# A change to a kernel

A Trainium2 kernel in raw Bass. Each change is traced through the code before it is run; then its result is given, and at the end why.

## The inputs

From the reference program:

~~~python
D_MODEL = 1024
BATCH = 1
SEQ = 512
DEPTH = 2
MLA_HEADS = 8
QK_NOPE_DIM = 64
QK_ROPE_DIM = 32
V_HEAD_DIM = 64
Q_LORA_RANK = 384
KV_LORA_RANK = 256
ROPE_THETA = 10000.0
Q_BLOCK = 128
MLA_WIDTH = MLA_HEADS * V_HEAD_DIM
POOL_WINDOWS = (2, 4, 8, 16)
POOL_GROUP_DIM = 64
POOL_WIDTH = len(POOL_WINDOWS) * POOL_GROUP_DIM
SG_HEADS = 4
SG_HEAD_DIM = 64
SG_WIDTH = SG_HEADS * SG_HEAD_DIM
SG_CHUNK = 128
D_MIX = MLA_WIDTH + POOL_WIDTH + SG_WIDTH
IN_COLS = Q_LORA_RANK + KV_LORA_RANK + QK_ROPE_DIM + POOL_WIDTH + 2 * SG_WIDTH
D_FF = -(-(8 * D_MODEL) // (3 * 256)) * 256
EPS = 1e-6
DEPTH_2 = 1
RET_HEADS = 4
RET_V_DIM = D_MODEL // 2 // RET_HEADS
RET_QK_DIM = RET_V_DIM // 2
RET_CHUNK = 128
ATT_HEAD_DIM = 64
ATT_HEADS = D_MODEL // 2 // ATT_HEAD_DIM
DILATED_CONFIGS = ((128, 1), (512, 4), (2048, 16))
N_EXPERTS = 16
EC_CAPACITY_FACTOR = 2
D_FF_EXPERT = 2048
RET_QK_W = RET_HEADS * RET_QK_DIM
RET_V_W = RET_HEADS * RET_V_DIM
MIX_WIDTH = RET_V_W + ATT_W
def setup_inputs(seed=0):
    out = dict(first_inputs(seed))
    for name, value in second_inputs(seed + 1).items():
        if name != "x":
            out[name + "_2"] = value
    return out
def setup_inputs(seed=0):
    import zlib
    import numpy as np
    out = dict(_drawn_inputs(seed))
    spreads = {}
    factors = {'q_norm': 2.809,
     'kv_norm': 2.76,
     'g_pre_mix_2': 4.912,
     'g_post_mix_2': 5.14,
     'g_post_ffn_2': 8.0}
    for name, (base, spread) in spreads.items():
        noise = np.random.default_rng([zlib.crc32(name.encode()), seed]).standard_normal(out[name].shape)
        drawn = base * np.exp(spread * noise) if base else spread * noise
        out[name] = __import__('jax').numpy.asarray(drawn.astype(out[name].dtype))
    for name, factor in factors.items():
        out[name] = (out[name] * factor).astype(out[name].dtype)
    return out
~~~

## The kernel

This version passes the check below. Parts that the changes do not touch are left out, as marked.

~~~python
from contextlib import ExitStack
import concourse.bass as bass
from concourse import mybir
F32 = mybir.dt.float32
F32R = mybir.dt.float32r
I32 = mybir.dt.int32
ALU = mybir.AluOpType
ACT = mybir.ActivationFunctionType
AX = mybir.AxisListType
P = 128
S = 512
TC = S // P
D = 1024
DK = D // P
BANK = 512
EPS = 1e-6
GN_EPS = 1e-5
LAYERS = 2
# ... lines 19 to 22 left out
ATT_SCALE = float(QK) ** -0.5
# ... lines 24 to 29 left out
GROUPS = 2
# ... lines 31 to 34 left out
N_FFN = 26
DOWN_TILES = -(-FG // 2)
GROUP_TILES = 2 * FG + 2 * DOWN_TILES
# ... lines 38 to 43 left out
ADA_TILES = 6 * D // (2 * P)
ADA_PER_GROUP = ADA_TILES // (LAYERS * GROUPS)
G_MIX, G_FFN, G_Q, G_KV, G_PS = 0, DK, 2 * DK, 2 * DK + QC, 2 * DK + QC + KVC
N_GAIN = G_PS + 2
PR_BS = N_GAIN + (N_GAIN % 2)
# ... lines 49 to 52 left out
C_ID, C_ONE, C_ROT, C_FREQ = 0, P, 2 * P, 2 * P + ROPE
# ... lines 54 to 56 left out
C_EPS = C_I2 + 64
C_GEPS = C_EPS + 1
N_CONST = C_GEPS + 1
RET_HEADS, RET_QK, RET_V = 4, 64, 128
DIL_HEADS, DIL_DIM = 8, 64
# ... lines 62 to 65 left out
EXPERTS, CAPACITY, D_EXP = 16, 2 * S // 16, 2048
# ... lines 67 to 69 left out
P2_PRE, P2_POST, P2_FPRE, P2_FPOST = 0, DK, 2 * DK, 3 * DK
P2_B = 4 * DK
P2_LOGIT = P2_B + 6 * DK
N_P2 = P2_LOGIT + 2 * RET_HEADS
SHIFT_M, SCALE_M, GATE_M, SHIFT_F, SCALE_F, GATE_F = (j * DK for j in range(6))
MT = 2 * D
E_TILES = 24
RAW_RING, SPLIT_RING = 6, 3
HALF_F = D_EXP // 2
X_LOADED = 5
X_PER_LAYER = 2 * TC * (1 + GROUPS)
# ... lines 81 to 84 left out
MAGIC = 12582912.0
PI_IN = 3.1415925
def build(nc, A):
    ctx = ExitStack()
    with ctx:
        def sb(name, shape, dt=F32, where=None):
# ... lines 91 to 101 stand in the diff
            "h_split lg_exp aff_done affT thr_d thr_bc ge_done pre_done moe_hi moe_lo moe_used y_out "
            "gate_out up_out gate_t up_t sc_done sc_add sgT sg_ready silu_m hf_m hhi hlo g2_ready gg_ready "
            "gat_done gat_out x_turned x_done acc_zero moe_free fin_ss fin_out "
        ).split()
        names += [f"moe_in{i}" for i in range(RAW_RING)]
        sem = {n: ctx.enter_context(nc.semaphore(n)) for n in names}
        bank = [ctx.enter_context(nc.psum_tensor(f"bank{i}", [P, BANK], F32)) for i in range(8)]
        const = sb("const", [P, N_CONST])
        ident, ones = const[:, C_ID:C_ID + P], const[:, C_ONE:C_ONE + P]
        x = sb("x", [P, TC, D])
# ... lines 112 to 114 left out
        junk = sb("junk", [P, D])
        stats = sb("stats", [P, 64])
        mods = sb("mods", [P, 6 * DK])
        p2 = sb("p2", [P, N_P2])
        b1 = ExitStack()
        param = sb("param", [P, N_PARAM], where=b1)
        trig = sb("trig", [P, 2, S], where=b1)
        ada = sb("ada", [P, 2, D], where=b1)
        angles = sb("angles", [P, 2, S], where=b1)
        cbc = sb("cbc", [P, D], where=b1)
        ada_sum = sb("ada_sum", [P, 2 * ADA_PER_GROUP], where=b1)
# ... lines 126 to 128 left out
        xn = sb("xn", [P, TC * D], where=b1)
# ... lines 130 to 144 left out
        rows = sb("rows", [P, 2, D])
        with ExitStack() as b2:
# ... lines 147 to 149 left out
            rvt = sb("rvt", [P, TC, S], where=b2)
# ... lines 151 to 161 left out
        with ExitStack() as b3:
            moe_raw = [sb(f"mraw{i}", [P, MT], where=b3) for i in range(RAW_RING - 1)] + [raw_t]
            h_hi = [sb(f"h_hi{i}", [P, D], F32R, where=b3) for i in range(TC)]
            h_lo = [sb(f"h_lo{i}", [P, D], F32R, where=b3) for i in range(TC - 1)]
            acc = sb("acc", [P, TC, D], where=b3)
            moe_hi = [whi_t] + [sb(f"mhi{i}", [P, MT], F32R, where=b3) for i in range(SPLIT_RING - 1)]
            asb = sb("asb", [P, 2, HALF_F], where=b3)
# ... lines 169 to 173 left out
            aff = sb("aff", [P, TC, EXPERTS], where=b3)
            affe = sb("affe", [P, (EXPERTS + 1) * TC], where=b3)
            slots = sb("slots", [P, (EXPERTS + 1) * TC], where=b3)
# ... lines 177 to 183 left out
        ysb, gathered = rows[:, 0, :], junk
        hn = [asb[:, 0, :], asb[:, 1, :], ysb, junk[:, :]]
        wr = hf[:, 0:DK * EXPERTS].rearrange("p (k e) -> p k e", e=EXPERTS)
        rt_s = sgl[:, :].rearrange("p (r i e) -> p r i e", i=TC, e=EXPERTS)
        offset = rt_s[:, 6:8]
        hTf = acc[:, :, :].rearrange("p i d -> p (i d)").rearrange("p (k t) -> p k t", t=S)
# ... lines 190 to 196 stand in the diff
        prob2 = [prob2_t[:, r, :] for r in range(2)]
        probT2 = [prob2_t[:, 2 + r, :] for r in range(2)]
        delta, lnm = rel[:, 0:REL], rel[:, REL:2 * REL]
        bst = gn[:, 0:6 * TC].rearrange("p (i s) -> p i s", s=6)
        mv = gn[:, 6 * TC:8 * TC].rearrange("p (i s) -> p i s", s=2)
# ... lines 202 to 207 left out
        OPENING, LAST = -1, EXPERTS - 1
        def is_round(e, which):
            return type(e) is int and e == which
# ... lines 211 to 224 left out
        def rel_cols(i):
            return slice(REL0 - i * P, REL0 - i * P + S)
# ... lines 227 to 259 left out
        def _(sp):
            sp.dma_start(x[:, :, :], A["x"].rearrange("b (i p) d -> p (b i) d", p=P)).then_inc(sem["x_in"], 16)
            sp.dma_start(const[:, :], A["const"]).then_inc(sem["const_in"], 16)
# ... lines 263 to 297 left out
            for i in range(TC):
                sp.wait_ge(sem["fin_out"], i + 1)
# ... lines 300 to 302 left out
        def _(act):
# ... lines 304 to 311 left out
            def squares(half, updates):
                for i in range(TC):
                    act.drain()
                    act.wait_ge(sem["x_upd"], updates + i + 1)
                    last = nc.scalar.activation(junk[:, 0:BANK], x[:, i, half * BANK:(half + 1) * BANK], ACT.Square,
                                                accum_out=stats[:, 24 * half + i:24 * half + i + 1])
                return last
            def norm_root(nn, updates):
                nc.scalar.activation(stats[:, 60:61], const[:, C_EPS:C_EPS + 1], ACT.Sqrt)
                squares(1, updates).then_inc(sem["nss"], 1)
                act.wait_ge(sem["nsum"], nn + 1)
                nc.scalar.activation(stats[:, 4:8], stats[:, 28:32], ACT.Sqrt, scale=1.0 / D,
                                     bias=const[:, C_EPS:C_EPS + 1]).then_inc(sem["nrt"], 1)
            def norm_hi(nn, g0):
                for k in range(DK):
                    act.wait_ge(sem["tr_done"], nn * DK + k + 1)
                    nc.scalar.activation(hTh[:, k, :], bank[4 + k % 4][:, :], ACT.Copy, scale=gain(g0 + k))\
                        .then_inc(sem["hn_hi"], 1)
# ... lines 330 to 332 left out
            nc.scalar.activation(cbc[:, :], cbc[:, :], ACT.Silu).then_inc(sem["silu_c"], 1)
            split(0, 0, 0)
            with act.Fori(0, LAYERS) as l:
                norm_root(l * 2, l * X_PER_LAYER + X_LOADED - TC)
# ... lines 337 to 342 left out
                for i in range(TC):
                    nc.scalar.activation(vz[:, i, :], bank[i][:, 0:SG_WIDTH], ACT.Gelu_apprx_tanh).then_inc(sem["v_out"], 1)
                for n in range(N_POOL, N_UQ):
                    c = n - N_POOL
                    b = bank[4 + c % 4]
                    split(l, 0, n + 1)
# ... lines 349 to 356 stand in the diff
                                             bias=const[:, C_EPS:C_EPS + 1]).then_inc(sem["rt_done"], 1)
                        nc.scalar.activation(rbc[:, 1, :], bank[1][:, :], ACT.Sqrt, scale=1.0 / KV_LORA,
                                             bias=const[:, C_EPS:C_EPS + 1]).then_inc(sem["rt_done"], 1)
                        act.wait_ge(sem["vss_done"], l + 1)
                        nc.scalar.activation(vstat[:, 1, :], vstat[:, 0, :], ACT.Sqrt, scale=1.0 / SG_DIM,
                                             bias=const[:, C_EPS:C_EPS + 1]).then_inc(sem["rt_done"], 1)
# ... lines 363 to 365 left out
                    elif n < N_KR:
                        nc.scalar.activation(craw[:, n - N_Q, :], b[:, :], ACT.Copy)
                        nc.scalar.activation(csq[:, n - N_Q, :], b[:, :], ACT.Square).then_inc(sem["proj_out"], 1)
# ... lines 369 to 373 left out
                for c in range(QC + KVC):
                    nc.scalar.activation(ch[:, c, :], craw[:, c, :], ACT.Copy, scale=gain(G_Q + c)).then_inc(sem["c_hi"], 1)
                for c in range(2):
                    act.wait_ge(sem["pmm_done"], l * 2 + c + 1)
                    nc.scalar.activation(hTh[:, 4 + c, :], bank[2 + c][:, :], ACT.Copy, scale=gain(G_PS + c))\
# ... lines 379 to 397 left out
                for it in range(HEADS * TC + 1):
                    if it < HEADS * TC:
# ... lines 400 to 402 left out
                        nc.scalar.activation(prob[it % 2], bank[it % 2][:, :], ACT.Exp, bias=astat[:, 1, it:it + 1],
                                             scale=ATT_SCALE, accum_out=astat[:, 2, it:it + 1]).then_inc(sem["p_done"], 1)
# ... lines 405 to 421 left out
                with act.Fori(0, GROUPS) as g:
                    for j in range(FG):
# ... lines 424 to 428 left out
                        act.wait_ge(sem["fr_done"], (l * GROUPS + g) * FG + j + 1)
# ... lines 430 to 440 left out
            def copy2(out, in_, name, **kw):
                nc.scalar.activation(out, in_, kw.pop("func", ACT.Copy), **kw).then_inc(sem[name], 1)
# ... lines 443 to 450 left out
            squares(1, LAYERS * X_PER_LAYER + X_LOADED - TC).then_inc(sem["nss"], 1)
            act.wait_ge(sem["nsum"], 5)
            nc.scalar.activation(stats[:, 4:8], stats[:, 28:32], ACT.Sqrt, scale=1.0 / D,
                                 bias=const[:, C_EPS:C_EPS + 1]).then_inc(sem["nrt"], 1)
            for i in range(TC):
                act.drain()
                act.wait_ge(sem["y_ready"], i + 1)
                last = nc.scalar.activation(junk[:, :], xh4[:, i, :], ACT.Square, accum_out=stats[:, 32 + i:33 + i])
            last.then_inc(sem["nss"], 1)
            act.wait_ge(sem["nsum"], 6)
            nc.scalar.activation(stats[:, 40:44], stats[:, 36:40], ACT.Sqrt, scale=1.0 / D,
                                 bias=const[:, C_EPS:C_EPS + 1]).then_inc(sem["nrt"], 1)
            act.wait_ge(sem["params_in"], 16 * (LAYERS + 1))
            for k in range(DK):
                act.wait_ge(sem["tmb"], k + 1)
                copy2(hTh[:, k, :], sm[:, k % 2, :], "hib")
                if k < 4:
                    act.wait_ge(sem["rows_done"], k // 2 + 1)
# ... lines 469 to 476 left out
            act.wait_ge(sem["sg_in"], 1)
# ... lines 478 to 484 left out
            for n in range(Q2["wo"]):
                split2(n + 1)
                f = by_feature(n)
                if f is not None:
                    used2(n)
                    dst = rqk[:, f, :] if f < 4 else aqk[:, f - 4, :]
                    scale = 1.0 if f < 2 or f >= 8 else RET_QK ** -0.5 if f < 4 else DIL_DIM ** -0.5
# ... lines 492 to 508 left out
            for it in range(DIL_HEADS * TC + 1):
                if it < DIL_HEADS * TC:
# ... lines 511 to 513 left out
                    copy2(prob2[it % 2], sm[:, it % 2, :], "p2_done", func=ACT.Exp, bias=ast2[:, 1, it:it + 1],
                          accum_out=ast2[:, 2, it:it + 1])
# ... lines 516 to 524 left out
            for half in range(2):
# ... lines 526 to 530 left out
                for i in range(TC):
                    act.drain()
                    last = nc.scalar.activation(junk[:, 0:BANK], bank[4 * half + i][:, :], ACT.Square,
                                                accum_out=st2[:, 4 * half + i:4 * half + i + 1])
# ... lines 535 to 543 left out
            nc.scalar.activation(stats[:, 4:8], stats[:, 0:4], ACT.Sqrt, scale=1.0 / D,
                                 bias=const[:, C_EPS:C_EPS + 1]).then_inc(sem["nrt"], 1)
            expert_tile_hi(OPENING, NEXT0)
            expert_tile_hi(OPENING, NEXT0 + 1)
            for k in range(DK):
                act.wait_ge(sem["hT_done"], k + 1)
                copy2(hTf[:, k, :], bank[k % 4][:, :], "hT_out", func=ACT.Identity, scale=mods[:, SCALE_F + k:SCALE_F + k + 1],
                      bias=mods[:, SHIFT_F + k:SHIFT_F + k + 1])
# ... lines 552 to 587 left out
            def expert_hi(e):
                this, ahead = not is_round(e, OPENING), not is_round(e, LAST)
                for n in range(0 if this else NEXT0, E_TILES):
# ... lines 591 to 599 left out
                    elif n == 6:
                        evac(asb[:, 0, :], 0, "gate_out", round_tile(e, 4)[1])
                    elif n == 10:
                        evac(asb[:, 1, :], 2, "up_out", round_tile(e, 8)[1])
# ... lines 604 to 609 left out
                    elif n == 18:
                        if this:
                            act.wait_ge(sem["sgT"], e + 1)
                            copy2(sgt[:, :], bank[7][:, :], "sg_ready")
                        if ahead:
                            evac(asb[:, 0, :], 0, "gate_out", round_tile(e, 16)[1])
                    elif n == 21 and ahead:
                        silu_gate(2 * e + 3)
                    elif n == 22 and ahead:
                        evac(asb[:, 1, :], 2, "up_out", round_tile(e, 19)[1] + 1)
            stash_tokens(1)
# ... lines 621 to 632 stand in the diff
                before, _ = tiles_before(l, g, n)
                s, w = n % 2, tile_width(n)
                dve.wait_ge(sem["hi_done"], before + 1)
                nc.vector.tensor_tensor(wlo[s][:, 0:w], raw[s][:, 0:w], whi[s][:, 0:w].bitcast(F32), ALU.subtract)\
                    .then_inc(sem["lo_done"], 1)
            def used(l, g, n):
                dve.wait_ge(sem["tile_used"], tiles_before(l, g, n)[0] + 3)
            def norm_scale(nn):
                dve.wait_ge(sem["nss"], nn + 1)
                nc.vector.tensor_tensor(stats[:, 28:32], stats[:, 0:4], stats[:, 24:28], ALU.add).then_inc(sem["nsum"], 1)
                dve.wait_ge(sem["nrt"], nn + 1)
                nc.vector.reciprocal(stats[:, 8:12], stats[:, 4:8])
                dve.drain()
                for i in range(TC):
                    last = nc.vector.tensor_scalar(xn4[:, i, :], x[:, i, :], stats[:, 8 + i:9 + i], None, ALU.mult)
                last.then_inc(sem["xn_done"], 1)
            def norm_lo(nn, g0):
                for k in range(DK):
                    dve.wait_ge(sem["hn_hi"], nn * DK + k + 1)
                    nc.vector.scalar_tensor_tensor(out=hTl[:, k, :], in0=bank[4 + k % 4][:, :], scalar=gain(g0 + k),
                                                   in1=hTh[:, k, :].bitcast(F32), op0=ALU.mult, op1=ALU.subtract)\
                        .then_inc(sem["hn_lo"], 1)
# ... lines 655 to 657 left out
            dve.sem_inc(sem["x_upd"], X_LOADED)
            dve.sem_inc(sem["ada_used"], 1)
            split(0, 0, 0)
            with dve.Fori(0, LAYERS) as l:
# ... lines 662 to 665 left out
                for n in range(N_POOL, N_UQ):
                    split(l, 0, n + 1)
                    if n == N_Q:
                        dve.wait_ge(sem["vsq_done"], l + 1)
                        nc.vector.tensor_reduce(vstat[:, 0, :], vsq.rearrange("p i (h e) -> p (i h) e", e=SG_DIM),
                                                AX.X, ALU.add).then_inc(sem["vss_done"], 1)
# ... lines 672 to 700 left out
                for c in range(2):
                    dve.wait_ge(sem["sg_done"], l * 2 + c + 1)
                    bias = param[:, PR_BS + c * P:PR_BS + (c + 1) * P].rearrange("p (a n) -> p a n", a=1)
# ... lines 704 to 758 left out
                def add_to_x(half, b0):
                    for i in range(TC):
                        cols = x[:, i, half * BANK:(half + 1) * BANK]
                        nc.vector.tensor_tensor(cols, bank[b0 + i][:, :], cols, ALU.add).then_inc(sem["x_upd"], 1)
# ... lines 763 to 773 left out
                with dve.Fori(0, GROUPS) as g:
                    lg = l * GROUPS + g
                    for j in range(FG):
                        n = N_FFN + 2 * j
                        split(l, g, n + 1)
                        if j < ADA_PER_GROUP:
                            dve.drain()
                            if j == 0:
                                dve.wait_ge(sem["silu_c"], 1)
                            dve.wait_ge(sem["ada_in"], (lg * ADA_PER_GROUP + j + 1) * 16)
                            for r in range(2):
                                if r:
                                    dve.drain()
                                last = nc.vector.tensor_tensor_reduce(
                                    out=junk[:, :], in0=ada[:, r, :], in1=cbc[:, :], scale=1.0, scalar=0.0, op0=ALU.mult,
                                    op1=ALU.add, accum_out=ada_sum[:, 2 * j + r:2 * j + r + 1])
                            last.then_inc(sem["ada_used"], 1)
                        split(l, g, n + 2)
                        used(l, g, n + 1)
                        dve.wait_ge(sem["silu_done"], lg * FG + j + 1)
                        nc.vector.tensor_tensor(fr[:, j % 2, :], sgr[:, j % 2, :], bank[2 * (j % 2) + 1][:, :], ALU.mult)\
                            .then_inc(sem["fr_done"], 1)
                        dve.wait_ge(sem["fhi"], lg * FG + j + 1)
# ... lines 797 to 803 stand in the diff
                            split(l, g, n + 1)
                        if q % DOWN_TILES == DOWN_TILES - 1:
                            half = q // DOWN_TILES
                            used(l, g, n)
                            add_to_x(half, 4 - 4 * half)
                    dve.wait_ge(sem["hi_done"], tiles_before(l, g, N_FFN + GROUP_TILES)[0] + 1)
# ... lines 810 to 820 left out
            dve.drain()
            dve.wait_ge(sem["fn_in"], 16)
            for i in range(TC):
                if i == 1:
                    dve.wait_ge(sem["nss"], 5)
                    V.tensor_tensor(stats[:, 28:32], stats[:, 0:4], stats[:, 24:28], ALU.add).then_inc(sem["nsum"], 1)
# ... lines 827 to 848 stand in the diff
            V.tensor_tensor(stats[:, 40:44], stats[:, 40:44], stats[:, 8:12], ALU.mult)
            dve.drain()
# ... lines 851 to 856 stand in the diff
                V.tensor_scalar(sm[:, k % 2, :], bank[k % 4][:, :], mods[:, SCALE_M + k:SCALE_M + k + 1],
                                mods[:, SHIFT_M + k:SHIFT_M + k + 1], ALU.mult, ALU.add).then_inc(sem["tmb"], 1)
                if k:
                    diff2(hTl[:, k - 1, :], sm[:, (k - 1) % 2, :], hTh[:, k - 1, :], "lob", "hib", k)
            diff2(hTl[:, DK - 1, :], sm[:, (DK - 1) % 2, :], hTh[:, DK - 1, :], "lob", "hib", DK)
            logit = p2[:, P2_LOGIT:P2_LOGIT + 2 * RET_HEADS]
            V.scalar_tensor_tensor(out=decay_lg[:, 0, :], in0=logit, scalar=-1.0, in1=logit, op0=ALU.mult, op1=ALU.max)\
                .then_inc(sem["sg_in"], 1)
            dve.wait_ge(sem["sg_exp"], 1)
            y, z, z2, ac = (decay_lg[:, r, :] for r in (1, 2, 3, 4))
            V.tensor_scalar(z, y, 2.0, None, ALU.add)
# ... lines 868 to 875 left out
            for k in (15, 13, 11, 9, 7, 5, 3):
                dve.drain()
                V.scalar_tensor_tensor(out=ac, in0=ac, scalar=1.0 / k, in1=z2, op0=ALU.add, op1=ALU.mult)
            dve.drain()
            V.scalar_tensor_tensor(out=ac, in0=ac, scalar=1.0, in1=z, op0=ALU.add, op1=ALU.mult)
            V.tensor_scalar(decay_lg[:, 5, :], logit, 0.0, None, ALU.min)
            dve.drain()
            V.scalar_tensor_tensor(out=decay_lg[:, 6, :], in0=ac, scalar=-2.0, in1=decay_lg[:, 5, :], op0=ALU.mult, op1=ALU.add)
# ... lines 884 to 896 left out
            dve.wait_ge(sem["rel_in"], 16)
            def retention_scores(u):
                h, j = u // TC, u % TC
                if j == 0:
                    if h == 0:
                        dve.wait_ge(sem["xf_done"], 1)
# ... lines 903 to 933 left out
            for n in range(Q2["wo"]):
# ... lines 935 to 937 left out
                elif n == Q2["aqk"] - 1:
                    used2(n)
                    for i in range(TC):
                        V.tensor_copy(rvt[:, i, :], bank[i][:, :]).then_inc(sem["rv_out"], 1)
# ... lines 942 to 957 left out
            for it in range(DIL_HEADS * TC + 2):
                if it < DIL_HEADS * TC:
# ... lines 960 to 965 left out
                    V.tensor_tensor_reduce(out=sm[:, it % 2, :], in0=bank[it % 2][:, :], in1=tab[:, h % 2, rel_cols(i)],
                                           scale=1.0, scalar=-3e38, op0=ALU.add, op1=ALU.max, accum_out=ast2[:, 0, it:it + 1])
# ... lines 968 to 988 left out
            V.tensor_tensor(st2[:, 0:4], st2[:, 0:4], st2[:, 4:8], ALU.add).then_inc(sem["post_r"], 1)
# ... lines 990 to 992 left out
            for p in range(2 * TC):
# ... lines 994 to 1001 left out
                if half:
                    dve.drain()
                    part = x[:, i, BANK:2 * BANK]
                    V.tensor_tensor(part, part, sm[:, 1, :], ALU.add).then_inc(sem["x2_own"], 1)
            dve.wait_ge(sem["nrt"], 7)
# ... lines 1007 to 1030 left out
            V.tensor_tensor(ex, lgt, over(stats[:, 12:16], EXPERTS), ALU.subtract).then_inc(sem["lg_sh"], 1)
# ... lines 1032 to 1036 left out
            V.tensor_tensor(aff[:, :, :], ex, over(stats[:, 20:24], EXPERTS), ALU.mult).then_inc(sem["aff_done"], 1)
# ... lines 1038 to 1097 left out
            def add_scattered(which, value):
                dve.wait_ge(sem["sc_done"], value)
                for i, b in enumerate(SCATTER_BANKS):
                    part = acc[:, i, which * BANK:(which + 1) * BANK]
                    last = V.tensor_tensor(part, bank[b][:, :], part, ALU.add)
                last.then_inc(sem["sc_add"], 1)
# ... lines 1104 to 1118 left out
                    elif n == 17 and this:
                        h_low(1, 2 * e + 2)
                    elif n == 20 and ahead:
                        dve.wait_ge(sem["gat_done"], e + 2)
                        dve.wait_ge(sem["gg_ready"], e + 2)
                        look_up(e + 2)
# ... lines 1125 to 1140 stand in the diff
            pool.dma_start(angles[R, 0, :].bitcast(I32), A["positions"].broadcast_to([ROPE, S])).then_inc(sem["pos_in"], 16)
            pool.dma_start(cbc[:, :], A["c"].broadcast_to([P, D])).then_inc(sem["cbc_in"], 16)
            pool.dma_start(param[:, :], A["params"][0]).then_inc(sem["params_in"], 16)
            pool.dma_start(p2[:, :], A["params2"]).then_inc(sem["p2_in"], 16)
            pool.wait_ge(sem["pos_in"], 16)
            pool.wait_ge(sem["const_in"], 16)
            ang, turns, t2, product = rbc[R, 0, :], rbc[R, 1, :], krw[R, :], angles[R, 1, :]
            nc.gpsimd.tensor_copy(ang, angles[R, 0, :].bitcast(I32))
            pool.drain()
            nc.gpsimd.tensor_scalar(ang, ang, const[R, C_FREQ:C_FREQ + 1], None, ALU.mult)
            for r, quarter in ((0, 0.25), (1, 0.0)):
                pool.drain()
                nc.gpsimd.tensor_scalar(turns, ang, 1.0 / TWO_PI, quarter, ALU.mult, ALU.add)
                for part in (MAGIC, -MAGIC):
                    pool.drain()
                    nc.gpsimd.tensor_scalar(turns, turns, part, None, ALU.add)
                pool.drain()
                for part, rest in ((PI2_A, ang), (PI2_B, t2), (PI2_C, t2)):
                    nc.gpsimd.tensor_scalar(product, turns, -part, None, ALU.mult)
                    pool.drain()
                    nc.gpsimd.tensor_tensor(t2, product, rest, ALU.add)
                    pool.drain()
                nc.gpsimd.tensor_scalar(t2, t2, quarter * TWO_PI, PI_IN, ALU.add, ALU.min)
                pool.drain()
                last = nc.gpsimd.tensor_scalar(angles[R, r, :], t2, -PI_IN, None, ALU.max)
            last.then_inc(sem["trig_arg"], 1)
            pool.drain()
            pool.wait_ge(sem["counts_in"], 16)
            with pool.Fori(0, LAYERS) as l:
# ... lines 1170 to 1175 left out
                nc.gpsimd.tensor_tensor(s2[:, :, 1:], hp[:, :, 0:W2 - 1], hp[:, :, 1:], ALU.add)
                pool.drain()
                nc.gpsimd.tensor_tensor(s4[:, :, 2:W2 - 1], s2[:, :, 1:W2 - 2], s2[:, :, 3:], ALU.add)
                pool.drain()
                nc.gpsimd.tensor_tensor(s8[:, 4:W2 - 3], s4[:, 1, 2:W2 - 5], s4[:, 1, 6:W2 - 1], ALU.add)
                pool.drain()
                lo, hi = slice(0, 64), slice(64, 128)
                mid = slice(PAD, PAD + S)
                pool.wait_ge(sem["const_in"], 16)
                nc.gpsimd.tensor_tensor(pooled[hi, 1, :], s8[hi, PAD - 4:PAD - 4 + S], s8[hi, PAD + 4:PAD + 4 + S], ALU.add)
# ... lines 1186 to 1193 left out
                pool.dma_start(param[:, :], A["params"][1:][bass.ds(l, 1)].rearrange("a p n -> p (a n)"))\
                    .then_inc(sem["params_in"], 16)
                with pool.Fori(0, GROUPS) as g:
                    for j in range(ADA_PER_GROUP):
                        t = (l * GROUPS + g) * ADA_PER_GROUP + j
                        pool.wait_ge(sem["ada_used"], t + 1)
                        pool.dma_start(ada[:, :, :], A["ada"][bass.ds(t, 1)].rearrange("a p (r d) -> p (a r) d", r=2))\
# ... lines 1201 to 1206 stand in the diff
            for i in range(TC):
                last = nc.gpsimd.tensor_scalar(x[:, i, :], xh4[:, i, :], stats[:, 8 + i:9 + i], None, ALU.mult)
            last.then_inc(sem["xf_done"], 1)
            pool.wait_ge(sem["rg_out"], TC)
            def gate_retention(h):
                c = slice(h * RET_V, (h + 1) * RET_V)
# ... lines 1213 to 1215 left out
            for h in range(DIL_HEADS):
# ... lines 1217 to 1219 left out
                nc.gpsimd.tensor_scalar(tab[:, h % 2, :], delta, -slope, 0.0, ALU.mult, ALU.add)
                pool.drain()
                nc.gpsimd.tensor_tensor(tab[:, h % 2, :], tab[:, h % 2, :], lnm, ALU.add).then_inc(sem["tab_ready"], 1)
# ... lines 1223 to 1229 left out
            for i in range(TC):
                part = x[:, i, 0:BANK]
                pool.wait_ge(sem["t_ready"], 2 * i + 1)
                nc.gpsimd.tensor_tensor(part, part, sm[:, 0, :], ALU.add).then_inc(sem["x2_upd"], 1)
            pool.dma_start(wr[:, :, :], A["w_router"].rearrange("(k p) e -> p k e", p=P)).then_inc(sem["wr_in"], 16)
            pool.wait_ge(sem["lg_done"], 1)
            for i in range(TC):
                pool.wait_ge(sem["h_out"], i + 1)
                nc.gpsimd.tensor_tensor(h_lo[i][:, :] if i < TC - 1 else h_lo[i], asb[:, i % 2, :], h_hi[i][:, :].bitcast(F32),
                                        ALU.subtract).then_inc(sem["h_split"], 1)
            pool.wait_ge(sem["back_done"], TC)
            nc.gpsimd.memset(acc[:, :, :], 0.0).then_inc(sem["acc_zero"], 1)
# ... lines 1242 to 1252 left out
        def _(pe):
# ... lines 1254 to 1263 left out
            def norm_T(nn, ready):
                pe.wait_ge(sem["xn_done"], ready)
                for k in range(DK):
                    if k >= 4:
                        pe.wait_ge(sem["hn_lo"], nn * DK + k - 3)
                    for i in range(TC):
                        last = nc.tensor.transpose(bank[4 + k % 4][:, i * P:(i + 1) * P], xn4[:, i, k * P:(k + 1) * P], ident)
                    last.then_inc(sem["tr_done"], 1)
            pe.wait_ge(sem["const_in"], 16)
            pe.sem_inc(sem["tile_used"], 2)
            with pe.Fori(0, LAYERS) as l:
                norm_T(l * 2, l * 2 + 1)
                for n in (0, 1):
                    arrived(l, 0, n)
                    for kk in range(4):
                        k = 4 * n + kk
                        pe.wait_ge(sem["hn_lo"], l * 16 + k + 1)
# ... lines 1281 to 1406 left out
                with pe.Fori(0, GROUPS) as g:
                    lg = l * GROUPS + g
                    for j in range(FG):
                        for up in range(2):
                            n = N_FFN + 2 * j + up
                            arrived(l, g, n)
                            if j >= 2:
                                pe.wait_ge(sem["fr_done"], lg * FG + j - 1)
                            else:
                                pe.wait_ge(sem["x_upd"], l * X_PER_LAYER + g * (2 * TC) + X_LOADED + TC + 2 + 2 * j)
                            for k in range(DK):
                                if j == 0 and up == 0:
                                    pe.wait_ge(sem["hn_lo"], l * 16 + 9 + k)
                                last = mm3(bank[2 * (j % 2) + up][:, :], w(n, k * P, (k + 1) * P), h(k), k == 0, k == DK - 1)
                            last.then_inc(sem["tile_used"], 1)
                    for half in range(2):
                        for q in range(DOWN_TILES):
                            n = N_FFN + 2 * FG + half * DOWN_TILES + q
                            arrived(l, g, n)
                            if half == 0:
                                pe.wait_ge(sem["flo"], lg * FG + min(2 * q + 2, FG))
                            for ff in range(min(2, FG - 2 * q)):
                                f = 2 * q + ff
                                for i in range(TC):
                                    last = mm3(bank[4 - 4 * half + i][:, :], (fTh[:, f, i * P:(i + 1) * P], fTl[:, f, i * P:(i + 1) * P]),
                                               w(n, ff * BANK, (ff + 1) * BANK), f == 0, f == FG - 1)
                            last.then_inc(sem["tile_used"], 1)
            def arrived2(n):
                pe.wait_ge(sem["lo_done"], MIX2_T0 + n + 3)
            def w2(n, a, b):
# ... lines 1437 to 1442 stand in the diff
                                            start=True, stop=True)
                last.then_inc(sem["rows_done"], 1)
            pe.wait_ge(sem["xn_done"], 5)
            for k in range(DK):
                if k >= 4:
                    pe.wait_ge(sem["tmb"], k - 3)
                for i in range(TC):
                    last = nc.tensor.transpose(bank[k % 4][:, i * P:(i + 1) * P], xb4[:, i, k * P:(k + 1) * P], ident)
                last.then_inc(sem["tr_done"], 1)
            pe.wait_ge(sem["rows_out"], 4)
            def feature_tile(n):
                f = by_feature(n)
                arrived2(n)
                if f >= 2:
                    pe.wait_ge(sem["pj2"], f - 1)
                for k in range(DK):
                    if f == 0:
                        pe.wait_ge(sem["lob"], k + 1)
                    last = mm3(bank[4 + f % 2][:, :], w2(n, k * P, (k + 1) * P), h(k), k == 0, k == DK - 1)
                last.then_inc(sem["tile_used"], 1)
            def token_tile(n, q, b0, order=range(DK), ready=None):
                arrived2(n)
                for kk in range(2):
# ... lines 1466 to 1468 left out
                    for i in range(TC):
                        last = mm3(bank[b0 + i][:, :], h(k, i * P, (i + 1) * P), w2(n, kk * BANK, (kk + 1) * BANK),
                                   q == 0 and kk == 0, q == 3 and kk == 1)
                last.then_inc(sem["tile_used"], 1)
            def retention_scores(u):
                hd, j = u // TC, u % TC
                r = slice(64 * (hd % 2), 64 * (hd % 2) + 64)
                if u == 0:
                    pe.wait_ge(sem["pj2"], 4)
# ... lines 1478 to 1481 left out
            def retention_sum(g):
                pe.wait_ge(sem["dec_done"], (g + 1) * TC)
                pe.wait_ge(sem["rv_out"], TC)
# ... lines 1485 to 1491 left out
            for n in range(Q2["wo"]):
# ... lines 1493 to 1496 left out
                elif n < Q2["av"]:
                    if n == Q2["rg"]:
                        pe.wait_ge(sem["pj2"], 12)
# ... lines 1500 to 1617 left out
            def expert_products(e):
                this, ahead = not is_round(e, OPENING), not is_round(e, LAST)
                for n in range(0 if this else NEXT0, E_TILES):
                    there, before, c = round_tile(e, n)
                    if there:
# ... lines 1623 to 1630 left out
                        elif n == 8:
                            pe.wait_ge(sem["hlo"], 2 * e + 1)
                            pe.wait_ge(sem["sc_add"], 2 * e + 2)
# ... lines 1634 to 1664 left out
                    elif n == 6:
                        pe.wait_ge(sem["sc_add"], 2 * e + 1)
# ... lines 1667 to 1695 left out
            pe.wait_ge(sem["y_out"], EXPERTS + 1)
            pe.wait_ge(sem["sg_ready"], EXPERTS + 1)
            for which in range(2):
                pe.wait_ge(sem["sc_add"], EXPERTS * 2 + which)
# ... lines 1700 to 1704 left out
def _tiles(a):
# ... lines 1706 to 1711 left out
    for l in range(LAYERS):
# ... lines 1713 to 1734 left out
        for g in range(GROUPS):
            g0 = N_FFN + g * GROUP_TILES
# ... lines 1737 to 1836 left out
~~~

## The check

Each version is built for the chip and then run in the instruction-level simulator with its race detector on. The run must end, and the outputs must be finite and agree with the reference within bounds. A version can fail by a data race, a semaphore race, a deadlock, NaN or inf, wrong values, a read of memory that it has not written, or a refusal by the build. The simulator fills memory that was never written with NaN and refuses most reads of bytes that still belong to an earlier tile.

## Change 1, to the kernel above

~~~diff
--- before.py
+++ after.py
@@ -91,11 +91,11 @@
             return (where or ctx).enter_context(nc.sbuf_tensor(name, shape, dt))
         names = (
             "const_in x_in counts_in cbc_in raw_in0 raw_in1 hi_done lo_done tile_used params_in params_free "
-            "pos_in trig_arg trig_done ada_in ada_used silu_c x_upd nss nsum nrt xn_done tr_done hn_hi hn_lo "
+            "pos_in trig_arg ada_in ada_used silu_c x_upd nss nsum nrt xn_done tr_done hn_hi hn_lo "
             "v_out vsq_done vss_done proj_out ssq_done rt_done cn_done c_hi c_lo vn_ready pool_ready "
             "pmm_done sg_done sgr mix_hi mix_lo qe_done q_raw rot_done q_rope k_done k_out v2_out s_done "
             "nm_done p_done tr2_done pts_done av_done a_out at_done silu_done fr_done fhi flo out_done p2_in "
-            "fn_in rel_in diag_done rows_done rows_out sg_in sg_exp xf_done y_ready tmb hib lob pj2 rv_out "
+            "mods_out fn_in rel_in diag_done rows_done rows_out sg_in sg_exp xf_done y_ready tmb hib lob pj2 rv_out "
             "rg_out av_out e_arg e_tab tab_free abs_done tab_ready rs_done dec_done y_done gn_var gn_rt yn "
             "ret_out s2_done nm2 p2_done tr3 pts2 av2 a2_out ct_done mh ml post_ss post_rt post_r t_ready "
             "x2_upd x2_own h_done hT_done hT_out wr_in lg_done lg_out lg_turned lg_sh back_done h_out "
@@ -190,7 +190,7 @@
         top = ysb[0:EXPERTS, 0:S]
         top8 = ysb[0:EXPERTS, S:S + 64]
         dthr = ysb[0:EXPERTS, S + 64:S + 64 + EXPERTS]
-        diag = rvt[:, :, :].rearrange("p i n -> p (i n)")[:, 0:2 * DK * P].rearrange("p (k n) -> p k n", n=P)
+        diag = ada[:, :, :].rearrange("p r (k n) -> p (r k) n", n=P)
         decayed = [xh2[:, r * TC * S:(r + 1) * TC * S].rearrange("p (j t) -> p j t", t=S) for r in range(2)]
         xh4 = xh2[:, :].rearrange("p (i d) -> p i d", i=TC)
         xb4 = cat
@@ -349,8 +349,7 @@
                     if n == N_Q + 1:
                         act.wait_ge(sem["trig_arg"], 1)
                         for r in range(2):
-                            last = nc.scalar.activation(trig[64:96, r, :], angles[64:96, r, :], ACT.Sin)
-                        last.then_inc(sem["trig_done"], 1)
+                            nc.scalar.activation(trig[64:96, r, :], angles[64:96, r, :], ACT.Sin)
                     if n == N_U:
                         act.wait_ge(sem["ssq_done"], l * 2 + 2)
                         nc.scalar.activation(rbc[:, 0, :], bank[0][:, :], ACT.Sqrt, scale=1.0 / Q_LORA,
@@ -621,12 +620,16 @@
             new_tokens(1)
             rounds(act, expert_hi)
             evac(ysb, 4, "y_out", EXPERTS * E_TILES)
-            act.wait_ge(sem["sc_add"], 2 * EXPERTS + 2)
-            for i in range(TC):
-                act.drain()
-                nc.scalar.activation(asb[:, 0, :], acc[:, i, :], ACT.Square, accum_out=stats[:, i:i + 1])
-            act.drain()
-            copy2(stats[:, 4:8], stats[:, 0:4], "fin_ss", func=ACT.Sqrt, scale=1.0 / D, bias=const[:, C_EPS:C_EPS + 1])
+            nc.scalar.activation(stats[:, 60:61], const[:, C_EPS:C_EPS + 1], ACT.Sqrt)
+            for which in range(2):
+                act.wait_ge(sem["sc_add"], 2 * EXPERTS + 1 + which)
+                for i in range(TC):
+                    act.drain()
+                    last = nc.scalar.activation(asb[:, 0, 0:BANK], acc[:, i, which * BANK:(which + 1) * BANK], ACT.Square,
+                                                accum_out=stats[:, 12 * which + i:12 * which + i + 1])
+            last.then_inc(sem["nss"], 1)
+            act.wait_ge(sem["nsum"], 7)
+            copy2(stats[:, 4:8], stats[:, 28:32], "fin_ss", func=ACT.Sqrt, scale=1.0 / D, bias=const[:, C_EPS:C_EPS + 1])
         @block.vector
         def _(dve):
             def split(l, g, n):
@@ -797,7 +800,8 @@
                         nc.vector.tensor_tensor(fTl[:, j, :], fr[:, j % 2, :], fTh[:, j, :].bitcast(F32), ALU.subtract)\
                             .then_inc(sem["flo"], 1)
                     dve.drain()
-                    nc.vector.tensor_copy(mods[:, bass.ds(lg * (2 * ADA_PER_GROUP), 2 * ADA_PER_GROUP)], ada_sum[:, :])
+                    nc.vector.tensor_copy(mods[:, bass.ds(lg * (2 * ADA_PER_GROUP), 2 * ADA_PER_GROUP)], ada_sum[:, :])\
+                        .then_inc(sem["mods_out"], 1)
                     for q in range(2 * DOWN_TILES):
                         n = N_FFN + 2 * FG + q
                         if q < 2 * DOWN_TILES - 1:
@@ -827,22 +831,11 @@
                 V.tensor_tensor(xh4[:, i, :], x[:, i, :], cbc[:, :], ALU.mult).then_inc(sem["y_ready"], 1)
             dve.wait_ge(sem["nrt"], 5)
             V.reciprocal(stats[:, 8:12], stats[:, 4:8])
-            dve.wait_ge(sem["p2_in"], 16)
-            V.tensor_tensor(mods[:, :], mods[:, :], p2[:, P2_B:P2_B + 6 * DK], ALU.add)
-            dve.drain()
-            for sc, g0 in ((SCALE_M, P2_PRE), (SCALE_F, P2_FPRE)):
-                V.scalar_tensor_tensor(out=mods[:, sc:sc + DK], in0=mods[:, sc:sc + DK], scalar=1.0, in1=p2[:, g0:g0 + DK],
-                                       op0=ALU.add, op1=ALU.mult)
-            for gt, g0 in ((GATE_M, P2_POST), (GATE_F, P2_FPOST)):
-                V.tensor_tensor(mods[:, gt:gt + DK], mods[:, gt:gt + DK], p2[:, g0:g0 + DK], ALU.mult)
+            dve.drain()
             dve.wait_ge(sem["nss"], 6)
             V.tensor_tensor(stats[:, 36:40], stats[:, 32:36], stats[:, 8:12], ALU.mult)
             dve.drain()
             V.tensor_tensor(stats[:, 36:40], stats[:, 36:40], stats[:, 8:12], ALU.mult).then_inc(sem["nsum"], 1)
-            for r, gt in enumerate((GATE_M, GATE_F)):
-                for k in range(DK):
-                    last = V.tensor_scalar(diag[:, r * DK + k, :], ident, mods[:, gt + k:gt + k + 1], None, ALU.mult)
-            last.then_inc(sem["diag_done"], 1)
             dve.wait_ge(sem["nrt"], 6)
             V.reciprocal(stats[:, 40:44], stats[:, 40:44])
             dve.drain()
@@ -851,6 +844,7 @@
             for i in range(TC):
                 last = V.tensor_scalar(xb4[:, i, :], xh4[:, i, :], stats[:, 40 + i:41 + i], None, ALU.mult)
             last.then_inc(sem["xn_done"], 1)
+            dve.wait_ge(sem["diag_done"], 1)
             for k in range(DK):
                 dve.wait_ge(sem["tr_done"], 4 * DK + k + 1)
                 dve.drain()
@@ -1125,16 +1119,21 @@
             look_up(0)
             expert_tile_lo(OPENING, NEXT0 + 2)
             rounds(dve, expert_lo)
+            scaled = [moe_raw[i // 2][:, (i % 2) * D:(i % 2 + 1) * D] for i in range(TC)]
             for which in range(2):
                 add_scattered(which, EXPERTS * 2 + which + 1)
+                dve.drain()
+                c = slice(which * BANK, (which + 1) * BANK)
+                for i in range(TC):
+                    V.tensor_tensor(scaled[i][:, c], acc[:, i, c], rows[:, 1, c], ALU.mult)
+            dve.wait_ge(sem["nss"], 7)
+            V.tensor_tensor(stats[:, 28:32], stats[:, 0:4], stats[:, 12:16], ALU.add).then_inc(sem["nsum"], 1)
             dve.wait_ge(sem["fin_ss"], 1)
             V.reciprocal(stats[:, 8:12], stats[:, 4:8])
             dve.drain()
             for i in range(TC):
-                V.scalar_tensor_tensor(out=acc[:, i, :], in0=acc[:, i, :], scalar=stats[:, 8 + i:9 + i], in1=rows[:, 1, :],
-                                       op0=ALU.mult, op1=ALU.mult)
-                dve.drain()
-                V.tensor_tensor(x[:, i, :], x[:, i, :], acc[:, i, :], ALU.add).then_inc(sem["fin_out"], 1)
+                V.scalar_tensor_tensor(out=x[:, i, :], in0=scaled[i], scalar=stats[:, 8 + i:9 + i], in1=x[:, i, :],
+                                       op0=ALU.mult, op1=ALU.add).then_inc(sem["fin_out"], 1)
         @block.gpsimd
         def _(pool):
             R = slice(64, 96)
@@ -1201,6 +1200,25 @@
                             .then_inc(sem["ada_in"], 16)
             pool.wait_ge(sem["ada_used"], ADA_TILES + 1)
             pool.dma_start(cbc[:, :], A["final_norm"].rearrange("(a d) -> a d", a=1).broadcast_to([P, D])).then_inc(sem["fn_in"], 16)
+            G = nc.gpsimd
+            pool.wait_ge(sem["p2_in"], 16)
+            pool.wait_ge(sem["mods_out"], LAYERS * GROUPS)
+            G.tensor_tensor(mods[:, :], mods[:, :], p2[:, P2_B:P2_B + 6 * DK], ALU.add)
+            for sc, g0 in ((SCALE_M, P2_PRE), (SCALE_F, P2_FPRE)):
+                v = mods[:, sc:sc + DK]
+                pool.drain()
+                G.tensor_scalar(v, v, 1.0, None, ALU.add)
+                pool.drain()
+                G.tensor_tensor(v, v, p2[:, g0:g0 + DK], ALU.mult)
+            for gt, g0 in ((GATE_M, P2_POST), (GATE_F, P2_FPOST)):
+                pool.drain()
+                G.tensor_tensor(mods[:, gt:gt + DK], mods[:, gt:gt + DK], p2[:, g0:g0 + DK], ALU.mult)
+            pool.drain()
+            for r, gt in enumerate((GATE_M, GATE_F)):
+                for k in range(DK):
+                    last = G.tensor_scalar(diag[:, r * DK + k, :], ident, mods[:, gt + k:gt + k + 1], None, ALU.mult)
+            last.then_inc(sem["diag_done"], 1)
+            pool.drain()
             pool.wait_ge(sem["x_upd"], LAYERS * X_PER_LAYER + X_LOADED)
             pool.dma_start(rel[:, :], A["rel"]).then_inc(sem["rel_in"], 16)
             pool.wait_ge(sem["xn_done"], 5)
@@ -1437,6 +1455,7 @@
                 t = (MIX2_T0 + n) % 2
                 return whi[t][:, a:b], wlo[t][:, a:b]
             pe.wait_ge(sem["diag_done"], 1)
+            pe.wait_ge(sem["x_upd"], LAYERS * X_PER_LAYER + X_LOADED - TC)
             for r in range(2):
                 for k in range(DK):
                     last = nc.tensor.matmul(bank[4 + 2 * r + k // 4][:, (k % 4) * P:(k % 4 + 1) * P], ones, diag[:, r * DK + k, :],
~~~

### Trace

1. Hunks in order.
 - Names: `trig_done` goes, `mods_out` comes.
 - `diag` moves from `rvt` to `ada`.
 - ACT loses the `trig_done` increment.
 - ACT tail: the square sums split by column half into `stats[0:4]` and `stats[12:16]`, with a handshake on `nss`/`nsum` at 7.
 - DVE increments `mods_out` per group.
 - DVE loses the modulation arithmetic and the `diag` writes, gains a drain, and waits on `diag_done` later.
 - DVE tail: products go to `scaled` in `moe_raw[0..1]`, then one fused op into `x`.
 - Pool takes over `mods` and `diag`.
 - PE waits on `x_upd` before the row matmuls to banks 4 to 7.

2. `trig_done`. Does any reader of `trig` lose its order? ACT writes `trig` at n == N_Q+1 and increments `rt_done` at N_U, later on the same in-order queue. The readers are in left-out lines. The diff changes no wait there, so any wait on `trig_done` would have to be an untouched line with a dead key. None is printed.

3. `diag` shape. `ada` is [P, 2, 1024]. Splitting 1024 as k=8, n=128 and merging r with k gives 16 blocks of 128. Index `r * DK + k` runs 0 to 15, so it is in bounds, fp32 as before.

4. Is `ada` free when Pool writes `diag`? ADA_TILES = 6*1024/256 = 24 and ADA_PER_GROUP = 6. DVE starts `ada_used` at 1 and adds one per tile after the r = 1 reduction, with a drain between r = 0 and r = 1. Pool waits for 25, so every load has landed and every read has finished. `mods_out` at 4 also lies after them.

5. `ada` belongs to `b1`, while later tensors of `b2` reuse that range. Could one be written while PE still reads `diag`? Candidates are `xh4`, `xb4` (alias `cat`) and the `rel` DMA, all active before the transposes. The placements of `xh2`, `cat` and `rel` are left out. One constraint is visible: DVE writes `xh4` while it reads `cbc`, which is also in `b1` and lies 4 KiB past `ada`. This makes a 16 KiB tensor at the bottom of `b2` unlikely, but does not place `rel`. `sm` is safe wherever it lies: its first write waits for `tr_done` 33, and PE issues those transposes after the row matmuls and finishes matmuls in program order. The item stays open on unseen lines.

6. `mods` on Pool. The wait `mods_out >= LAYERS * GROUPS` is 4. DVE increments after (l,g) = (0,0), (0,1), (1,0), (1,1), on copies at columns 0, 12, 24, 36 of width 12, which fill all 48. Each copy follows a drain after `ada_sum`. Pool waits `p2_in` 16 for its own DMA and had `const_in` earlier for `ident`.

7. Pool arithmetic. First mods + b. Then, for SCALE_M and SCALE_F, a drain, +1, a drain, times gain. Then a drain and a gate product, twice. Then a drain before `diag`. The value (m+1)*g matches the removed op. Each partition is handled by the same Q7 core throughout, and the drains also stand between dependents. All operands are SBUF, which GpSimd may use. The last `tensor_scalar` increments `diag_done` after fifteen earlier independent ones; the completion of one Pool instruction needs all eight cores, and each core takes its shares in sequence, so those are done too.

8. Readers of the new values. DVE waits `diag_done` before the loop reading `mods[SCALE_M]`, and the `logit` read of `p2` follows it. Pool passed `p2_in` before that increment, so the removed `p2_in` wait is inherited. ACT's read of SCALE_F at `hT_out` comes after many DVE handoffs such as `tmb`.

9. DVE stats. After `V.reciprocal(stats[:, 8:12], ...)` the removed block had held the only drain. The new `dve.drain()` stands before the product with `stats[8:12]`, which closes the same-engine read after write.

10. PE and banks 4 to 7. Formerly `diag_done` came from DVE after its adds; now Pool may signal while DVE is still adding. X_PER_LAYER = 2*4*3 = 24, so the final `x_upd` is 48+5 = 53. In the last group half 0 reads banks 4 to 7 through `add_to_x(0, 4)` and takes the count to 49; half 1 reads banks 0 to 3 and reaches 53. The wait is 48+5-4 = 49, exactly the evacuation of banks 4 to 7. PE's own half-1 products are earlier on its queue. Transposes into banks 0 to 3 wait `xn_done` 5, which DVE issues after all adds.

11. Can this block? Pool needs `ada_used` and `mods_out` from DVE's loop; PE needs `diag_done`. Between the loop and its own `diag_done` wait, DVE needs `fn_in` (issued by Pool first), `nss` and `nrt` (ACT, which needs `nsum` and `y_ready`). No link needs PE's rows. There is no cycle.

12. Tail counts. `add_scattered(which, 33 + which)` closes the scatter. PE waits `sc_add` 32 and 33 before those scatters, and the former ACT wait of 34 was the end. So 33 marks half 0 and 34 half 1. At 33 ACT reads columns 0:512 of `acc` while DVE may write 512:1024, which are disjoint; DVE's `scaled` only reads `acc`.

13. `asb[:, 0, 0:BANK]` is now overwritten from 33, one step sooner. Its earlier readers feed PE products that precede the final scatter, and `sc_done` 33 follows them. Successive writes are drained.

14. `nss`/`nsum` values. Four norms in the loop, then 5 and 6 in the opening of the second part. The post-mix root uses `stats[0:4]` directly and raises `nrt` to 7; `nss` has no printed increment there. ACT's tail gives `nss` 7, DVE adds and gives `nsum` 7, ACT takes the root of `stats[28:32]` and gives `fin_ss`. The softmax use of `stats[12:16]` ended long before.

15. `scaled`: `moe_raw[0]` and `[1]` are 2048 wide, so i = 0..3 gives two 1024-wide slices each, none overlapping. Who still reads or fills them? Each arriving expert tile is split before PE uses it, and PE's final scatter follows every product, so DMA, ACT and DVE uses are over. Both halves are written before the final reads: c = 0:512 and 512:1024. A drain precedes the reads of `acc`, and another after the reciprocal covers `scaled` and `stats[8:12]`.

16. Final op: scaled * r + x, in place, all SBUF at partition 0. It equals the former acc*r*row + x to rounding. Each op raises `fin_out`, 1 to 4, and SP stores per i.

17. Weighing. Nothing printed fails. The riskiest access is `diag` in `ada` during the layer switch: the `ada_used` wait of 25 closes its front, and its back rests on unseen placements, where a race with `rel` or `xh2` would be met first. The bank reuse is closed by the `x_upd` wait of 49. The forecast is a pass, with a data race as the main alternative.

Verdict before the run: it passes the check (chance of passing: 77 in 100).

### Result

The version passed the check.

## Why change 1 passed

A near version failed with a data race:

~~~text
RaceCondition: Single-core race (core 0)
READ(stats) without proper synchronization with prior op WRITE(stats) which is DVE instruction #855, but this READ is only synchronized with DVE instructions through #854.
Prior Instruction I-3803 : DVE Reciprocal wait:S[nrt]>=5 out=[dt.float32@stats_set+8:[[64, 128], [1, 4]]] in=[dt.float32@stats_set+4:[[64, 128], [1, 4]]] 
Current Instruction I-3805 : DVE TensorTensor wait:S[nss]>=6 out=[dt.float32@stats_set+36:[[64, 128], [1, 4]]] in=[dt.float32@stats_set+32:[[64, 128], [1, 4]], dt.float32@stats_set+8:[[64, 128], [1, 4]]] op=AluOpType.mult 
~~~

From that version to this one:

~~~diff
--- before.py
+++ after.py
@@ -832,4 +832,5 @@
             dve.wait_ge(sem["nrt"], 5)
             V.reciprocal(stats[:, 8:12], stats[:, 4:8])
+            dve.drain()
             dve.wait_ge(sem["nss"], 6)
             V.tensor_tensor(stats[:, 36:40], stats[:, 32:36], stats[:, 8:12], ALU.mult)
~~~

The delicate place is where DVE arithmetic was taken out. `V.reciprocal(stats[:, 8:12], stats[:, 4:8])` is followed by a product that reads `stats[:, 8:12]`. In the kernel before the change, the block between them held a `dve.drain()` after the `mods` addition, and that drain covered the reciprocal too. Moving the block to Pool removed it.

The near version lacks only the added `dve.drain()`. Its message names the pair: Reciprocal I-3803 writes `stats` from +8, TensorTensor I-3805 reads from +8, and the read is synchronized only through DVE #854 while the write is #855. The wait `dve.wait_ge(sem["nss"], 6)` does not help, because ACT's work that it counts did not wait for the reciprocal.

The deciding rule, from the message and the Trainium skill's Vector page, is that queue order on DVE does not make a same-engine read after write safe. The PSUM page supplies the remedy: a drain waits for the engine to go fully idle. No chip run of either version is shown.

The other moved orders have lines too. `pe.wait_ge(sem["x_upd"], LAYERS * X_PER_LAYER + X_LOADED - TC)` is 49, after banks 4 to 7 are evacuated. `ada_used` at 25 frees `ada` before `diag` is written, and `diag_done` guards the DVE reads of `mods`.

The trace in hindsight. The forecast was right. Step 9 decided it: it found that the removed block held the only drain between the reciprocal and its reader, and that the new one replaces it. Recounted: 24 ada tiles, `ada_used` 25, `mods_out` 4, `x_upd` 49 and 53, `sc_add` 33 and 34, and `tr_done` 33 all agree with the code. Step 5 rested on left-out placements of `xh2`, `cat` and `rel`, with a guess from `cbc`; the pass settles that doubt for the checker's layout only. Steps 2, 14 and 15 also leaned on left-out lines, for the `trig` readers, the `nss` count and the ring's last uses.

To carry over. When a block of Vector instructions moves to another engine, check whether a drain inside it also ordered a write before the block with a read after it; a wait on another engine's semaphore does not replace that drain unless that engine had itself waited for the write.
